# A change to a kernel

A Trainium2 kernel in Tile. Each change is traced through the code before it is run; then its result is given, and at the end why.

## The inputs

From the reference program:

~~~python
D_MODEL = 1024
BATCH = 1
SEQ = 1024
DEPTH = 2
N_MIXERS = 2
BLK = 128
ROPE_THETA = 500000.0
EPS = 1e-6
NEG_INF = -1e30
DILATED_GROUPS = ((128, 1), (512, 4), (2048, 16))
A_N_GROUPS = len(DILATED_GROUPS)
A_HEAD_DIM = 128
A_HEADS = D_MODEL // A_HEAD_DIM
A_WIDTH = A_HEADS * A_HEAD_DIM
A_ROT = A_HEAD_DIM // 4
A_QKV = 3 * A_N_GROUPS * A_WIDTH
A_IN = A_QKV + A_WIDTH
B_HEADS = 8
B_HEAD_DIM = 64
B_WIDTH = B_HEADS * 2 * B_HEAD_DIM
B_ROT = B_HEAD_DIM // 4
B_IN = 4 * B_WIDTH
N_A_LAYERS = (DEPTH + 1) // 2
N_B_LAYERS = DEPTH // 2
kernel_name = "hybrid_dilated_diff_gated_trunk"
_drawn_inputs = setup_inputs
def setup_inputs(seed: int = 0) -> dict:
    key = jax.random.key(seed)
    ks = jax.random.split(key, 10)
    f32 = jnp.float32
    x = jax.random.normal(ks[0], (BATCH, SEQ, D_MODEL), f32)
    a_norm = 1.0 + 0.02 * jax.random.normal(ks[1], (N_A_LAYERS, D_MODEL), f32)
    a_w_in = jax.random.normal(ks[2], (N_A_LAYERS, D_MODEL, A_IN), f32) * D_MODEL ** -0.5
    a_w_out = jax.random.normal(ks[3], (N_A_LAYERS, A_WIDTH, D_MODEL), f32) * A_WIDTH ** -0.5
    b_norm = 1.0 + 0.02 * jax.random.normal(ks[4], (N_B_LAYERS, D_MODEL), f32)
    b_w_in = jax.random.normal(ks[5], (N_B_LAYERS, D_MODEL, B_IN), f32) * D_MODEL ** -0.5
    b_lambda = 0.1 * jax.random.normal(ks[6], (N_B_LAYERS, 4, B_HEAD_DIM), f32)
    b_subln = 1.0 + 0.02 * jax.random.normal(ks[7], (N_B_LAYERS, 2 * B_HEAD_DIM), f32)
    b_w_out = jax.random.normal(ks[8], (N_B_LAYERS, B_WIDTH, D_MODEL), f32) * B_WIDTH ** -0.5
    final_norm = 1.0 + 0.02 * jax.random.normal(ks[9], (D_MODEL,), f32)
    return {"x": x, "a_norm": a_norm, "a_w_in": a_w_in, "a_w_out": a_w_out,
            "b_norm": b_norm, "b_w_in": b_w_in, "b_lambda": b_lambda,
            "b_subln": b_subln, "b_w_out": b_w_out, "final_norm": final_norm}
def setup_inputs(seed=0):
    import zlib
    import numpy as np
    out = dict(_drawn_inputs(seed))
    spreads = {}
    factors = {'a_norm': 8.0, 'b_norm': 3.839, 'b_subln': 7.499, 'final_norm': 2.85}
    for name, (base, spread) in spreads.items():
        noise = np.random.default_rng([zlib.crc32(name.encode()), seed]).standard_normal(out[name].shape)
        drawn = base * np.exp(spread * noise) if base else spread * noise
        out[name] = __import__('jax').numpy.asarray(drawn.astype(out[name].dtype))
    for name, factor in factors.items():
        out[name] = (out[name] * factor).astype(out[name].dtype)
    return out
~~~

## The kernel

This version passes the check below. Parts that the changes do not touch are left out, as marked.

~~~python
import heapq
import math
from collections import deque
from contextlib import ExitStack
import concourse.bass as bass
import concourse.tile as tile
from concourse import mybir
from concourse._compat import with_exitstack
FT = mybir.dt.float32
FR = mybir.dt.float32r
AF = mybir.ActivationFunctionType
OP = mybir.AluOpType
AX = mybir.AxisListType
D = 1024
# ... lines 15 to 21 stand in the diff
SHUF_B = [i + 8 if i < 8 else i - 8 if i < 16 else i for i in range(32)]
LAM_INIT = 0.8 - 0.6 * math.exp(-0.3)
K8 = ((0, 1, 2, 3), (4, 5, 6, 7))
def half(t, h):
    return t[:, h * 512:(h + 1) * 512]
def tok_order(ap, g):
    if g == 0:
        return ap
    return ap.rearrange("p (l r) -> p r l", r=4 * g)
def group_view(t, g, h):
    if g == 0:
        return half(t, h)
    return t.rearrange("p (r h l) -> p h r l", r=4 * g, h=2)[:, h]
def wcols(w, width, start, n, ks):
    return bass.AP(tensor=w.tensor, offset=w.offset + ks[0] * 128 * width + start,
                   ap=[[width, 128], [128 * width, len(ks)], [1, n]])
class Program:
    def __init__(self, ctx, tc, ins, out):
        self.tc, self.nc, self.i, self.out = tc, tc.nc, ins, out
        nc = self.nc
        sb = ctx.enter_context(tc.tile_pool(name="slots", bufs=1))
        dr = ctx.enter_context(tc.tile_pool(name="scratch", bufs=1, space=bass.MemoryType.DRAM))
        ctx.enter_context(tc.manual_schedule())
        cst = sb.tile([128, 512], FT, name="cst")
# ... lines 46 to 51 stand in the diff
        self.ident, self.mask, self.mask2 = cst[:, 0:128], cst[:, 128:384], cst[:, 384:512]
# ... lines 53 to 59 stand in the diff
        self.w_d = [dr.tile([3, 2, S], FT, name=f"wd{p}") for p in range(4)]
# ... lines 61 to 68 stand in the diff
        if self.psum_ctx:
            self.psum_ctx.close()
        self.psum_ctx = ExitStack()
        ps = self.psum_ctx.enter_context(self.tc.tile_pool(name="psum", bufs=1, space=bass.MemoryType.PSUM))
        self.banks = {n: [ps.tile([128, 512 * b], FT, name=f"{n}{i}") for i in range(c)] for n, (c, b) in shapes.items()}
    def bank(self, name):
        t = self.banks[name]
        return t[self.ring("bank_" + name, len(t))]
    def ring(self, name, n):
        c = self.count[name] = self.count.get(name, -1) + 1
        return c % n
    def take(self, dt=FT):
        self.free -= 1
# ... lines 82 to 125 stand in the diff
                for h in (2 * p, 2 * p + 1):
                    add1(ai, 10240, (g * 24 + h) * 128)
                    add1(ai, 10240, (g * 24 + 8 + h) * 128)
            if p < 3:
                add1(ai, 10240, 9216 + 256 * p)
                add1(ai, 10240, 9216 + 256 * p + 128)
            else:
                add(ai, 10240, [(9216 + 256 * p, 256)], 8)
        tail(self.i["a_w_out"])
        for p in range(4):
            add(bi, 4096, [(2048 + 256 * p, 256)], 8)
            for h in (2 * p, 2 * p + 1):
                add1(bi, 4096, h * 128)
                if h < 7:
                    add1(bi, 4096, 1024 + h * 128)
                    add1(bi, 4096, 3072 + h * 128)
                else:
                    add(bi, 4096, [(1024 + h * 128, 128), (3072 + h * 128, 128)], 8)
        tail(self.i["b_w_out"])
# ... lines 145 to 155 stand in the diff
                self.dma.dma_start(dst[:, b], ap)
            self.raw[c].append(s)
    def split_piece(self, c, j):
        if c >= len(self.chunks) or j >= 2 * len(self.chunks[c][0]):
            return
        part, h = divmod(j, 2)
        _, nk, w = self.chunks[c][0][part]
        if h == 0:
            self.hi[c].append(self.take(FR))
            self.lo[c].append(self.take(FR))
        n = nk * w // 2
        self.split(*(t[c][part][:, h * n:(h + 1) * n] for t in (self.raw, self.hi, self.lo)))
        if h == 1:
            self.give(self.raw[c][part])
    def split(self, raw, hi, lo):
        self.nc.scalar.activation(hi, raw, AF.Copy)
        self.nc.vector.tensor_sub(lo, raw, hi.bitcast(FT))
# ... lines 173 to 181 stand in the diff
        self.at += 1
        if self.at == n:
            self.give(*self.hi.pop(self.c), *self.lo.pop(self.c))
        self.tick()
    def w(self, k, c0, n):
        parts = self.chunks[self.c][0]
        p = 0
        while k >= parts[p][1]:
            k -= parts[p][1]
            p += 1
        o = k * parts[p][2] + c0
        return (self.hi[self.c][p][:, o:o + n], self.lo[self.c][p][:, o:o + n])
    def mm3(self, out, a, b, first, last):
        mm = self.nc.tensor.matmul
        mm(out, lhsT=a[0], rhs=b[0], start=first, stop=False)
        mm(out, lhsT=a[0], rhs=b[1], start=False, stop=False)
        mm(out, lhsT=a[1], rhs=b[0], start=False, stop=last)
    def pbank(self):
        return self.bank("pp")
    def hnr(self, k, sel):
        return [sel(t[:, k, :]) for t in self.hn]
    def t_unit(self, c0, h, evac, *args):
        b = self.pbank()
        for q in range(2):
            for k in range(4 * q, 4 * q + 4):
                self.mm3(b, self.w(k, c0, 128), self.hnr(k, lambda t: half(t, h)), k == 0, k == 7)
            if q:
                evac(b, h, *args)
            self.end_slot()
    def t_chunk(self, evac, *args):
        self.begin_chunk()
        for h in range(2):
            self.t_unit(0, h, evac, *args)
    def v_block(self, t, g, b):
        if g == 0:
            return t[:, b * 128:(b + 1) * 128]
        if g == 1:
            c, n = divmod(b, 2)
            return half(t, n).rearrange("p (l c) -> p c l", c=4)[:, c]
        return t.rearrange("p (l r) -> p r l", r=8)[:, b]
    def v_chunk(self, g, before=None):
        self.begin_chunk()
        vs = [self.take(), self.take()]
        for b in range(8):
            if before:
                before(b)
            if b % 2 == 0:
                bank = self.pbank()
            for k in range(8):
                self.mm3(bank[:, (b % 2) * 256:(b % 2) * 256 + 256], self.hnr(k, lambda t: self.v_block(t, g, b)),
                         self.w(k, 0, 256), k == 0, k == 7)
            if b % 2:
                self.nc.scalar.activation(half(vs[b // 4], b % 4 // 2), bank, AF.Copy)
            self.end_slot()
        return vs
    def rstd(self, src, i, n, junk, **kw):
        nc = self.nc
        ss = self.sm["ss"][:, i:i + 1] if n == D else self.sm["os"][:, i:i + 1]
        nc.scalar.activation(junk, src, AF.Square, accum_out=ss, **kw)
        nc.gpsimd.tensor_scalar(ss, ss, 1.0 / n, EPS, op0=OP.mult, op1=OP.add)
        nc.gpsimd.tensor_tensor(ss, ss, self.sm["mhalf"], op=OP.pow)
        return ss
    def norm_a(self, src, i, gain, dst):
        rs = self.rstd(src, i, D, dst)
        self.nc.vector.scalar_tensor_tensor(dst, src, rs, gain, op0=OP.mult, op1=OP.mult)
    def norm_b(self, xn, i):
        nc = self.nc
        for q in range(2):
            b = self.bank("tt")
            for k in range(4):
                c = (4 * q + k) * 128
                nc.tensor.transpose(b[:, k * 128:(k + 1) * 128], xn[:, c:c + 128], self.ident)
            hi, lo = (t[:, 4 * q:4 * q + 4, i * 128:(i + 1) * 128] for t in self.hn)
            bv = b.rearrange("p (k n) -> p k n", k=4)
            nc.scalar.activation(hi, bv, AF.Copy)
            nc.vector.tensor_sub(lo, bv, hi.bitcast(FT))
    def x_rows(self, t, i, c0=0, n=D):
        return bass.AP(tensor=t.tensor, offset=t.offset + i * 128 * D + c0, ap=[[D, 128], [1, n]])
    def row_bcast(self, t, n, offset=0):
# ... lines 261 to 279 stand in the diff
                before = self.start_tile if p == 0 and g == 0 else None
                c = dict(p=p, g=g, left=2 * (4 if g < 2 else 2), s1=2 * (4 if g < 2 else 2))
                c["v"] = self.v_chunk(g, before)
                for hh in range(2):
                    q, k = self.take(), self.take()
                    self.t_chunk(self.rope_a, q, g)
                    self.t_chunk(self.rope_a, k, g)
                    e = dict(c=c, hh=hh, q=q, k=k, left=4 if g < 2 else 2, U=None, U_all=self.U)
                    if hh == 0:
                        c["st"] = self.sm["st"][:, 32 * self.ring("st", 3):][:, :32]
                    for u in range(e["left"]):
                        self.units.append((0.75 if g < 2 else 0.87, self.a_s1, (e, u)))
            zt = [self.take(), self.take()]
            self.zt = zt
            self.U_zt = (self.U, zt)
            self.pend[p] = (self.U, zt)
            if p < 3:
                for hh in range(2):
                    self.t_chunk(self.z_a, zt[hh])
# ... lines 299 to 314 stand in the diff
            n = (stat * 2 + hh) * 8 + b
            return st[:, n:n + 1]
        nblk = 2 if g < 2 else 4
        wid = 512 // nblk
        spans = []
        for j in range(nblk):
            b = nblk * u + j
            if g == 2:
                spans.append((j * 128, 128, b * 128, self.mask2))
            elif (b > 0 if g == 0 else b % 2):
                spans.append((j * 256, 256, (b - 1) * 128, self.mask))
            else:
                spans.append((j * 256 + 128, 128, b * 128, self.mask[:, 128:]))
        for j, (o, n, k0, m) in enumerate(spans):
            b = nblk * u + j
            nc.tensor.matmul(bank[:, o:o + n], lhsT=q[:, b * 128:(b + 1) * 128], rhs=k[:, k0:k0 + n],
                             start=True, stop=True)
        for j, (o, n, k0, m) in enumerate(spans):
            b = nblk * u + j
            nc.vector.tensor_tensor_reduce(P[:, o:o + n], bank[:, o:o + n], m, op0=OP.add, op1=OP.max,
                                           scale=1.0, scalar=-3e38, accum_out=col(0, b))
        for j, (o, n, k0, m) in enumerate(spans):
            b = nblk * u + j
            nc.vector.tensor_scalar_mul(nb[:, j:j + 1], col(0, b), -SCALE_A)
            nc.scalar.activation(P[:, o:o + n], P[:, o:o + n], AF.Exp, bias=nb[:, j:j + 1], scale=SCALE_A,
# ... lines 340 to 365 stand in the diff
        bank = self.bank("uu")
        nblk = len(spans)
        for j, (o, n, k0, m) in enumerate(spans):
            for x in range(0, n, 128):
                kb = (k0 + x) // 128
# ... lines 371 to 376 stand in the diff
        if g == 0:
            nc.vector.tensor_copy(U[:, u * 256:(u + 1) * 256], bank[:, :256])
        elif g == 1:
            nc.vector.tensor_copy(U.rearrange("p (n l c) -> p c n l", n=2, c=4)[:, u],
                                  bank[:, :256].rearrange("p (n l) -> p n l", n=2))
        else:
            nc.vector.tensor_copy(U.rearrange("p (l r) -> p r l", r=8)[:, 4 * u:4 * u + 4],
                                  bank.rearrange("p (r l) -> p r l", r=4))
        self.inflight -= 1
        c["left"] -= 1
        if c["left"] == 0:
            self.give(*c["v"])
    def a_stats(self, c):
        nc, g, p = self.nc, c["g"], c["p"]
        bank = self.bank("tt")
        s = self.take()
        nc.tensor.transpose(bank[:32, :128], c["st"], self.ident)
        nc.vector.tensor_copy(s[:32, :128], bank[:32, :128])
        d = self.stat_d[p]
        self.dma.dma_start(s_out(d, d.offset + g * 4 * S, [[128, 32], [1, 128]]), s[:32, :128])
        self.give(s)
        if g == 2:
            self.later(2, self.a_weights1, p)
    def a_weights1(self, p):
        s, r = self.take(), self.take()
        cm = s[:16, :768].rearrange("p (g s n) -> p g s n", g=3, s=2)
        d = self.stat_d[p]
        self.dma.dma_start(cm[:, 0], s_out(d, d.offset, [[128, 16], [2 * S, 2], [1, 128]]))
        for g in (1, 2):
            n = 32 // g
            for st in range(2):
                for hh in range(2):
                    self.dma.dma_start(r[hh * 8:hh * 8 + 8, (g * 2 + st) * 128:][:, :128].rearrange("p (r l) -> p r l", l=n),
                                       s_out(d, d.offset + ((g * 2 + st) * 2 + hh) * S, [[n, 8], [256 // g, 4 * g], [1, n]]))
        self.later(2, self.a_weights2, p, s, cm, r)
    def a_weights2(self, p, s, cm, r):
        nc = self.nc
        s2 = r
        for g in (1, 2):
            for st in range(2):
                nc.vector.tensor_copy(cm[:, g, st].rearrange("p (l r) -> p l r", r=4 * g),
                                      r[:16, (g * 2 + st) * 128:][:, :128].rearrange("p (r l) -> p l r", r=4 * g))
# ... lines 419 to 424 left out
        nc.scalar.activation(s2[:16, :384], s2[:16, :384], AF.Exp, scale=SCALE_A)
# ... lines 426 to 429 left out
        nc.vector.scalar_tensor_tensor(e, e, 0.5, Z[:, None, :].to_broadcast([16, 3, 128]), op0=OP.mult, op1=OP.mult)
        d = self.w_d[p]
        self.dma.dma_start(s_out(d, d.offset, [[128, 16], [2 * S, 3], [1, 128]]), e)
        self.give(s, s2)
        self.later(2, self.a_combine1, p, 0)
    def a_combine1(self, p, hh):
        W = []
        for g in range(3):
            s = self.take()
            self.dma.dma_start(s, self.row_bcast(self.w_d[p], S, (g * 2 + hh) * S))
            W.append(s)
        self.later(2, self.a_combine2, p, hh, W, 0)
    def a_combine2(self, p, hh, W, step):
        nc = self.nc
        U, zt = self.pend[p]
        U = [U[g, hh] for g in range(3)]
        z = zt[hh]
        if step < 3:
            nc.vector.tensor_mul(U[step], U[step], W[step])
            self.give(W[step])
        elif step == 3:
            nc.vector.tensor_add(U[0], U[0], U[1])
        elif step == 4:
            nc.vector.tensor_add(U[0], U[0], U[2])
            self.give(U[1], U[2])
        else:
            nc.vector.tensor_mul(z, U[0], z)
            self.give(U[0])
            self.y_done(0, 2 * p + hh, z)
            if hh == 0:
                self.a_combine1(p, 1)
            return
        self.later(1, self.a_combine2, p, hh, W, step + 1)
# ... lines 463 to 512 stand in the diff
                                     bs[j // 2][:, (j % 2) * 256:][:, :256])
            if i % 4 == 3:
                for j in range(4):
# ... lines 516 to 531 stand in the diff
        nc.scalar.activation(q1[0:64], f[0:64], AF.Copy)
        nc.scalar.activation(q2[64:128], f[64:128], AF.Copy)
        nc.vector.tensor_sub(q1[64:128], f[0:64], q1[0:64].bitcast(FT))
        nc.vector.tensor_sub(q2[0:64], f[64:128], q2[64:128].bitcast(FT))
    def put_k(self, f, h, dst):
        nc = self.nc
        k1, k2, kl = (half(d, h) for d in dst)
        nc.scalar.activation(k1[0:64], f[0:64], AF.Copy)
        nc.scalar.activation(k2[64:128], f[64:128], AF.Copy)
        nc.scalar.activation(k1[64:128], f[0:64], AF.Copy)
        nc.scalar.activation(k2[0:64], f[64:128], AF.Copy)
# ... lines 543 to 549 stand in the diff
            for hh in range(2):
                h = 2 * p + hh
# ... lines 552 to 578 stand in the diff
        pair = self.banks["ss"][br]
        q, kh, kl = e["q"][br], e["k"][br], e["k"][2]
        r0 = 64 * br
        for x in range(pc):
            o = pair[:, x * 512:x * 512 + w]
            nc.tensor.matmul(o, lhsT=q[:, i * 128:i * 128 + 128], rhs=kh[:, x * w:x * w + w],
                             start=True, stop=False)
            nc.tensor.matmul(o, lhsT=q[r0:r0 + 64, i * 128:i * 128 + 128],
# ... lines 587 to 593 stand in the diff
            src, dst = pair[:, :w], P[:, :w]
        else:
            src = pair.rearrange("p (x n) -> p x n", x=2)[:, :, :w]
            dst = P[:, :n].rearrange("p (x n) -> p x n", x=2)
        nc.vector.tensor_reduce(mx, src, AX.X if pc == 1 else AX.XY, OP.max)
# ... lines 599 to 653 stand in the diff
        for j in range(4):
            nc.tensor.transpose(bank[:, j * 128:(j + 1) * 128], on[:, j * 128:(j + 1) * 128], self.ident)
# ... lines 656 to 666 stand in the diff
        for i in range(2):
            x_in[i] = self.take()
            self.dma.dma_start(x_in[i], self.x_rows(I["x"], i))
            if i == 0:
                self.dma.dma_start(self.cst, I["cst"])
                self.gain = self.take()
                self.dma.dma_start(self.gain, self.row_bcast(I["a_norm"], D))
                self.load_chunk(0)
        for i in range(2, 8):
            x_in[i] = self.take()
            self.dma.dma_start(x_in[i], self.x_rows(I["x"], i))
        self.tab = [self.take(), self.take()]
        for t, n in zip(self.tab, ("cos_a", "sin_a")):
# ... lines 680 to 688 stand in the diff
                xn[i] = self.take()
                self.norm_a(x_in[i], i, self.gain, xn[i])
                self.give(x_in[i])
                if i == 7:
                    self.give(self.gain)
        def nb(i):
            if i < 8:
                self.norm_b(xn[i], i)
                self.give(xn[i])
        na(0)
        na(1)
        nb(0)
        for j in range(4):
            self.split_piece(0, j)
        def start_tile(b):
            na(b + 2)
# ... lines 705 to 711 stand in the diff
        def done_a(i, x1):
            self.dma.dma_start(self.x1_d[i], x1)
            xb[i] = self.take()
            self.norm_a(x1, i, gain_b, xb[i])
            self.give(x1)
            if i >= 2:
                self.norm_b(xb[i - 2], i - 2)
                self.give(xb[i - 2])
# ... lines 720 to 735 stand in the diff
        nc.vector.tensor_scalar_mul(self.sm["sub"], self.sm["sub"], 0.5 * (1.0 - LAM_INIT))
        lam = self.sm["lam"]
        pr = s[:, :256].rearrange("p (a b d) -> p a b d", a=2, b=2)
        m = s[:, 256:384].rearrange("p (a d) -> p a d", a=2)
        nc.vector.tensor_mul(m, pr[:, :, 0], pr[:, :, 1])
        nc.vector.tensor_reduce(lam[:, 0:2], m, AX.X, OP.add)
        nc.scalar.activation(lam[:, 0:2], lam[:, 0:2], AF.Exp)
        nc.vector.tensor_sub(lam[:, 2:3], lam[:, 1:2], lam[:, 0:1])
        nc.vector.tensor_scalar_add(lam[:, 3:4], lam[:, 2:3], -LAM_INIT)
        self.nlam = lam[:, 3:4]
# ... lines 746 to 752 stand in the diff
            o = self.take()
            self.norm_a(x2, i, gain_f, o)
            self.dma.dma_start(self.x_rows(self.out, i), o)
            self.give(x2, o)
        def load_x1(dst, i, c0):
            self.dma.dma_start(dst, self.x1_d[i, :, c0:c0 + 256])
        self.out_proj(load_x1, done_b)
        self.give(gain_f)
        self.psum_ctx.close()
        assert self.free == N_SLOTS
def s_out(d, offset, ap):
    return bass.AP(tensor=d.tensor, offset=offset, ap=ap)
# ... lines 765 to 767 left out
_INS = ["x", "a_norm", "a_w_in", "a_w_out", "b_norm", "b_w_in", "b_lambda", "b_subln", "b_w_out", "final_norm"]
_OUT = ((1, S, D), "float32")
# ... lines 770 to 789 left out
def kernel(**inputs):
# ... lines 791 to 799 left out
    for name, v in data.items():
        a = _np.ascontiguousarray(v)
        arrays[f"in_{name}_dram"] = a
        args[name] = nc.dram_tensor(f"in_{name}_dram", a.shape, _mybir.dt.from_np(a.dtype), kind="ExternalInput").ap()
    out = nc.dram_tensor("out_0_dram", _OUT[0], _mybir.dt.from_np(_np.dtype(_OUT[1])), kind="ExternalOutput").ap()
# ... lines 805 to 808 left out
~~~

## The check

Each version is built for the chip and then run in the instruction-level simulator with its race detector on. The run must end, and the outputs must be finite and agree with the reference within bounds. A version can fail by a data race, a semaphore race, a deadlock, NaN or inf, wrong values, a read of memory that it has not written, or a refusal by the build. The simulator fills memory that was never written with NaN and refuses most reads of bytes that still belong to an earlier tile. Tile gives a tile its slot at its first write; tiles of one tag take their slots in the order in which the code first writes them, while other ready work may be reordered; a deadlock over slots is found when the kernel is built.

## Change 1, to the kernel above

~~~diff
--- before.py
+++ after.py
@@ -15,7 +15,8 @@
 S = 1024
 EPS = 1e-6
 NEG = -1e30
-N_SLOTS = 34
+N_SLOTS = 30
+N_HALVES = 8
 SCALE_A = 128 ** -0.5
 SCALE_B = 64 ** -0.5
 SHUF_A = [(i + 16) % 32 for i in range(32)]
@@ -46,6 +47,7 @@
         small = sb.tile([128, 512], FT, name="small")
         self.hn = [sb.tile([128, 8, S], FR, name=f"hn{i}") for i in range(2)]
         self.sb, self.free, self.low = sb, N_SLOTS, N_SLOTS
+        self.hfree, self.hlow, self.halves = N_HALVES, N_HALVES, []
         self.count = {}
         self.psum_ctx = None
         self.cst = cst
@@ -53,7 +55,7 @@
         at = 0
         self.sm = {}
         for n, w in (("mhalf", 1), ("sub", 1), ("lam", 4), ("ss", 8), ("nb", 32), ("st", 96),
-                     ("mx", 8), ("l", 16), ("rl", 16), ("co", 8), ("os", 8), ("sc", 8)):
+                     ("mx", 16), ("l", 16), ("rl", 16), ("co", 8), ("os", 8), ("junk", 128)):
             self.sm[n] = small[:, at:at + w]
             at += w
         self.stat_d = [dr.tile([3, 2, 2, S], FT, name=f"sd{p}") for p in range(4)]
@@ -61,8 +63,9 @@
         self.y_d = [[dr.tile([128, S], FT, name=f"yd{l}{h}") for h in range(6)] for l in range(2)]
         self.x1_d = dr.tile([8, 128, D], FT, name="x1d")
         self.t = self.seq = 0
-        self.tasks, self.pieces, self.units = [], [], deque()
-        self.inflight, self.limit = 0, 3
+        self.tasks, self.units = [], deque()
+        self.pieces = {"T": deque(), "V": deque()}
+        self.inflight, self.limit, self.reserve = 0, 4, 0
         self.credit, self.rate = 0.0, 0.8
         self.dma = nc.sync
     def psum(self, **shapes):
@@ -82,44 +85,59 @@
         self.low = min(self.low, self.free)
         assert self.free >= 0
         return self.sb.tile([128, 1024], dt, name=f"slot{self.ring('slot', 1 << 30)}", tag="slot", bufs=N_SLOTS)
+    def take_half(self):
+        if not self.hfree:
+            return self.take()
+        self.hfree -= 1
+        self.hlow = min(self.hlow, self.hfree)
+        t = self.sb.tile([128, 512], FT, name=f"half{self.ring('half', 1 << 30)}", tag="half", bufs=N_HALVES)
+        self.halves.append(t)
+        return t
     def give(self, *ss):
-        self.free += len(ss)
+        for s in ss:
+            if any(s is h for h in self.halves):
+                self.halves = [h for h in self.halves if h is not s]
+                self.hfree += 1
+            else:
+                self.free += 1
     def later(self, lag, fn, *a):
         self.seq += 1
         heapq.heappush(self.tasks, (self.t + lag, self.seq, fn, a))
-    def piece(self, lag, cost, fn, *a):
-        self.seq += 1
-        heapq.heappush(self.pieces, (self.t + lag, self.seq, cost, fn, a))
+    def piece(self, kind, lag, cost, fn, *a):
+        self.pieces[kind].append((self.t + lag, cost, fn, a))
     def tick(self):
         self.t += 1
         while self.tasks and self.tasks[0][0] <= self.t:
             _, _, fn, a = heapq.heappop(self.tasks)
             fn(*a)
         self.credit = min(self.credit + self.rate, 2.5)
-        while self.credit > 0:
-            if self.pieces and self.pieces[0][0] <= self.t:
-                _, _, cost, fn, a = heapq.heappop(self.pieces)
-            elif self.units and self.inflight < self.limit:
-                cost, fn, a = self.units.popleft()
-                self.inflight += 1
-            else:
-                break
+        for kind in "TV":
+            q = self.pieces[kind]
+            if q and q[0][0] <= self.t and self.credit > 0:
+                _, cost, fn, a = q.popleft()
+                self.credit -= cost
+                fn(*a)
+        if self.units and self.inflight < self.limit and self.free >= self.reserve and self.credit > 0:
+            cost, fn, a = self.units.popleft()
+            self.inflight += 1
             self.credit -= cost
             fn(*a)
     def busy(self):
-        return self.tasks or self.pieces or self.units
+        return self.tasks or self.pieces["T"] or self.pieces["V"] or self.units
     def make_chunks(self):
         ai, bi = self.i["a_w_in"], self.i["b_w_in"]
         L = []
+        def parts(w, width, ranges, kss):
+            n = len(ranges) * ranges[0][1]
+            return [([wcols(w, width, c, m, ks) for c, m in ranges], len(ks), n) for ks in kss]
         def add(w, width, ranges, slots, kss=K8):
-            n = len(ranges) * ranges[0][1]
-            L.append(([([wcols(w, width, c, m, ks) for c, m in ranges], len(ks), n) for ks in kss], slots))
+            L.append((parts(w, width, ranges, kss), slots, len(kss)))
         def add1(w, width, start):
-            L.append(([([wcols(w, width, start, 128, range(8))], 8, 128)], 4))
+            L.append(([([wcols(w, width, start, 128, range(8))], 8, 128)], 4, 1))
         def tail(w):
-            for j in range(4):
+            for j in range(3):
                 add(w, D, [(256 * j, 256)], 8, ((0, 1, 2, 3), (4, 5)))
-            add(w, D, [(0, 1024)], 8, ((6,), (7,)))
+            L.append((parts(w, D, [(768, 256)], ((0, 1, 2, 3), (4, 5))) + parts(w, D, [(0, 1024)], ((6,), (7,))), 16, 2))
         for p in range(4):
             for g in range(3):
                 add(ai, 10240, [(((g * 3 + 2) * 8 + 2 * p) * 128, 256)], 8)
@@ -145,11 +163,13 @@
         self.chunks = L
         self.raw, self.hi, self.lo = {}, {}, {}
         self.c = -1
-    def load_chunk(self, c):
+    def load_chunk(self, c, rest=False):
         if c >= len(self.chunks):
             return
-        self.raw[c], self.hi[c], self.lo[c] = [], [], []
-        for aps, nk, w in self.chunks[c][0]:
+        parts, _, first = self.chunks[c]
+        if not rest:
+            self.raw[c], self.hi[c], self.lo[c] = [], [], []
+        for aps, nk, w in parts[first:] if rest else parts[:first]:
             s = self.take()
             dst = s[:, :nk * w].rearrange("p (k b n) -> p b k n", k=nk, b=len(aps))
             for b, ap in enumerate(aps):
@@ -173,9 +193,13 @@
     def begin_chunk(self):
         self.c += 1
         self.at = 0
-        self.load_chunk(self.c + 2)
+        self.load_chunk(self.c + 1, True)
+        if self.chunks[self.c][1] < 8:
+            self.load_chunk(self.c + 2)
     def end_slot(self):
         n = self.chunks[self.c][1]
+        if n >= 8 and self.at == n // 2 - 2:
+            self.load_chunk(self.c + 2)
         nxt = 2 * len(self.chunks[self.c + 1][0]) if self.c + 1 < len(self.chunks) else 0
         for j in range(self.at * nxt // (n - 1), (self.at + 1) * nxt // (n - 1)):
             self.split_piece(self.c + 1, j)
@@ -261,19 +285,22 @@
         return bass.AP(tensor=t.tensor, offset=t.offset + offset, ap=[[0, 128], [1, n]])
     def rope_a(self, bank, h, dst, g):
         nc = self.nc
-        sh = half(self.sh, self.ring("sh", 2))[0:32]
+        tmp = self.take_half()
+        sh = tmp[0:32, :512]
         nc.vector.stream_shuffle(sh, bank[0:32], SHUF_A)
         nc.scalar.activation(group_view(dst, g, h), tok_order(bank, g), AF.Copy)
         nc.vector.tensor_mul(sh, sh, half(self.tab[1], h)[0:32])
         d = group_view(dst[0:32], g, h)
         nc.vector.tensor_mul(d, tok_order(bank[0:32], g), tok_order(half(self.tab[0], h)[0:32], g))
         nc.vector.tensor_add(d, d, tok_order(sh, g))
+        self.give(tmp)
     def z_a(self, bank, h, zt):
         nc = self.nc
         d = half(zt, h)
         nc.scalar.activation(d, bank, AF.Tanh, scale=0.5)
         nc.vector.scalar_tensor_tensor(d, d, 1.0, bank, op0=OP.add, op1=OP.mult)
     def layer_a(self):
+        self.projected = False
         for p in range(4):
             self.U = {}
             for g in range(3):
@@ -299,16 +326,16 @@
             else:
                 self.rate = 1.2
                 self.begin_chunk()
+                self.reload_y(0)
                 for h in range(2):
                     for hh in range(2):
                         self.t_unit(128 * hh, h, self.z_a, zt[hh])
-                    self.load_y(0, h)
     def a_s1(self, e, u):
         nc, c = self.nc, e["c"]
         g, hh = c["g"], e["hh"]
         q, k = e["q"], e["k"]
         bank = self.bank("ss")
-        P = half(self.Pr[self.ring("pr", 4) // 2], self.count["pr"] % 2)
+        P = self.take_half()
         nb = self.sm["nb"][:, 4 * self.ring("nb", 8):][:, :4]
         st = c["st"]
         def col(stat, b):
@@ -340,26 +367,27 @@
                                  accum_out=col(1, b))
         c["s1"] -= 1
         if c["s1"] == 0:
-            self.piece(3, 0.2, self.a_stats, c)
+            self.piece("T", 3, 0.2, self.a_stats, c)
         if u == (3 if g < 2 else 1):
             self.give(q, k)
-        self.piece(2, 0.44, self.a_s2, e, u, P, spans)
+        self.piece("T", 3, 0.44, self.a_s2, e, u, P, spans)
     def a_s2(self, e, u, P, spans):
         nc = self.nc
         bank = self.bank("tt")
-        PT = half(self.PTr[self.ring("ptr", 4) // 2], self.count["ptr"] % 2)
+        PT = self.take_half()
         lo = min(o for o, *_ in spans)
         for o, n, k0, m in spans:
             for x in range(o, o + n, 128):
                 nc.tensor.transpose(bank[:, x:x + 128], P[:, x:x + 128], self.ident)
         if lo:
-            nc.vector.tensor_copy(PT[:, lo:], bank[:, lo:])
+            nc.vector.tensor_copy(PT[:, lo:512], bank[:, lo:])
         elif spans[1][0] == 384:
             nc.vector.tensor_copy(PT[:, :256], bank[:, :256])
-            nc.vector.tensor_copy(PT[:, 384:], bank[:, 384:])
+            nc.vector.tensor_copy(PT[:, 384:512], bank[:, 384:])
         else:
-            nc.scalar.activation(PT, bank, AF.Copy)
-        self.piece(2, 0.8, self.a_s3, e, u, PT, spans)
+            nc.scalar.activation(PT[:, :512], bank, AF.Copy)
+        self.give(P)
+        self.piece("V", 2, 0.8, self.a_s3, e, u, PT, spans)
     def a_s3(self, e, u, PT, spans):
         nc, c = self.nc, e["c"]
         g, hh = c["g"], e["hh"]
@@ -371,6 +399,7 @@
                 nc.tensor.matmul(bank[:, j * 128:(j + 1) * 128],
                                  lhsT=c["v"][kb // 4][:, (kb % 4) * 256 + hh * 128:][:, :128],
                                  rhs=PT[:, o + x:o + x + 128], start=x == 0, stop=x + 128 == n)
+        self.give(PT)
         if e["U"] is None:
             e["U"] = e["U_all"][g, hh] = self.take()
         U = e["U"]
@@ -463,50 +492,66 @@
     def y_done(self, l, h, y):
         if h < 6:
             self.dma.dma_start(self.y_d[l][h], y)
+            self.stored.add((l, h))
             self.give(y)
+        elif not self.projected:
+            self.later(1, self.y_done, l, h, y)
         else:
-            hi, lo = self.y[h] = self.take(FR), self.take(FR)
             for q in range(2):
-                self.split(half(y, q), half(hi, q), half(lo, q))
-            self.give(y)
-    def load_y(self, l, h):
-        raw = [self.take() for _ in range(3)]
-        for j in range(6):
-            self.dma.dma_start(half(raw[j // 2], j % 2), half(self.y_d[l][j], h))
-        for j in range(6):
-            self.y[j] = [t[:, j, :] for t in self.hn]
-            self.split(half(raw[j // 2], j % 2), *(half(t, h) for t in self.y[j]))
-        self.give(*raw)
+                self.later(q, self.put_y, q, y, h, q * 512, q == 1)
+    def reload_y(self, l):
+        self.back = set()
+        for h in range(2):
+            for j in range(6):
+                self.later(4 * h + (4 if h == 0 else 2) + j // 2, self.load_y, l, h, j)
+    def load_y(self, l, h, j):
+        if (l, j) not in self.stored or not self.hfree:
+            self.later(1, self.load_y, l, h, j)
+            return
+        raw = self.take_half()
+        self.dma.dma_start(raw[:, :512], half(self.y_d[l][j], h))
+        self.later(2, self.put_y, h, raw, j)
+    def put_y(self, h, raw, j, o=0, free=True):
+        self.y[j] = [t[:, j, :] for t in self.hn]
+        self.back.add((h, j))
+        self.split(raw[:, o:o + 512], *(half(t, h) for t in self.y[j]))
+        if free:
+            self.give(raw)
     def yr(self, h, i):
         return [t[:, i * 128:(i + 1) * 128] for t in self.y[h]]
     def out_proj(self, load_x, done):
         nc = self.nc
+        self.projected = True
+        while any((0, j) not in self.back for j in range(6)):
+            self.tick()
         part = []
+        def heads_0_5(j, i):
+            b = self.pbank()[:, :256]
+            for h in range(6):
+                self.mm3(b, self.yr(h, i), self.w(h, 0, 256), h == 0, h == 5)
+            d = part[j][i // 4][:, (i % 4) * 256:][:, :256]
+            nc.vector.tensor_add(d, d, b)
+            self.end_slot()
         for j in range(4):
             self.begin_chunk()
             part.append([self.take(), self.take()])
             for i in range(8):
                 load_x(part[j][i // 4][:, (i % 4) * 256:][:, :256], i, 256 * j)
-            for i in range(8):
-                b = self.pbank()[:, :256]
-                for h in range(6):
-                    self.mm3(b, self.yr(h, i), self.w(h, 0, 256), h == 0, h == 5)
-                d = part[j][i // 4][:, (i % 4) * 256:][:, :256]
-                nc.vector.tensor_add(d, d, b)
-                self.end_slot()
+            if j < 3:
+                for i in range(8):
+                    assert all((i // 4, h) in self.back for h in range(6))
+                    heads_0_5(j, i)
         self.rate = 9.0
-        self.limit = 4
         while self.busy():
             self.tick()
-        self.begin_chunk()
         for i in range(8):
+            heads_0_5(3, i)
             x1 = self.take()
             bs = []
             for n in range(2):
                 b = self.pbank()
                 for h in (6, 7):
-                    wk = [half(t[self.c][h - 6], n) for t in (self.hi, self.lo)]
-                    self.mm3(b, self.yr(h, i), wk, h == 6, h == 7)
+                    self.mm3(b, self.yr(h, i), [half(t[self.c][h - 4], n) for t in (self.hi, self.lo)], h == 6, h == 7)
                 bs.append(b)
             for j in range(4):
                 nc.vector.tensor_add(x1[:, 256 * j:256 * j + 256], part[j][i // 4][:, (i % 4) * 256:][:, :256],
@@ -516,16 +561,16 @@
                     self.give(part[j][i // 4])
             done(i, x1)
             self.end_slot()
-        for h in (6, 7):
-            self.give(*self.y.pop(h))
     def rope_b(self, bank, h, evac, dst):
         nc = self.nc
-        f, sh = half(self.f, self.ring("f", 2)), half(self.sh, self.ring("shb", 2))
+        ft, st = self.take_half(), self.take_half()
+        f, sh = ft[:, :512], st[:, :512]
         nc.vector.stream_shuffle(sh, bank, SHUF_B)
         nc.vector.tensor_mul(f, bank, half(self.tab[0], h))
         nc.vector.tensor_mul(sh, sh, half(self.tab[1], h))
         nc.vector.tensor_add(f, f, sh)
         evac(f, h, dst)
+        self.give(ft, st)
     def put_q(self, f, h, dst):
         nc = self.nc
         q1, q2 = half(dst[0], h), half(dst[1], h)
@@ -543,7 +588,8 @@
         nc.vector.tensor_sub(kl[0:64], f[0:64], k1[0:64].bitcast(FT))
         nc.vector.tensor_sub(kl[64:128], f[64:128], k2[64:128].bitcast(FT))
     def layer_b(self):
-        self.limit, self.rate, self.inflight = 2, 1.4, 0
+        self.projected = False
+        self.limit, self.rate, self.inflight, self.reserve = 4, 1.3, 0, 3
         for p in range(4):
             vc = dict(left=16)
             vc["v"] = self.v_chunk(0, self.b_start if p == 0 else None)
@@ -552,27 +598,28 @@
                 q = [self.take(FR), self.take(FR)]
                 self.t_chunk(self.rope_b, self.put_q, q)
                 k = [self.take(FR) for _ in range(3)]
-                e = dict(h=h, hh=hh, q=q, k=k, vc=vc, ons={})
+                e = dict(h=h, hh=hh, q=q, k=k, vc=vc, left=8, on=[None, None], done=[0, 0])
                 if h < 7:
                     self.t_chunk(self.rope_b, self.put_k, k)
                     e["z"] = self.take()
                     self.t_chunk(self.z_a, e["z"])
                 else:
                     e["z"] = self.take()
+                    self.reserve = 4
                     self.begin_chunk()
+                    self.reload_y(1)
                     for x in range(2):
                         self.t_unit(0, x, self.rope_b, self.put_k, k)
                         self.t_unit(128, x, self.z_a, e["z"])
-                        self.load_y(1, x)
-                for i in range(8):
-                    self.units.append((self.b_cost(i), self.b_s1, (e, i, 0, None)))
+                for i in (7, 0, 6, 1, 5, 2, 4, 3):
+                    self.units.append((2 * self.b_cost(i), self.b_s1, (e, i, 0, None)))
     def b_cost(self, i):
         n = (i + 1) * 128
         return 0.45 if n < 256 else 2 * n * 0.216 / 512
     def b_s1(self, e, i, br, un):
         nc = self.nc
         if un is None:
-            un = dict(P=[None, None], r=self.ring("unit", 4))
+            un = dict(P=[None, None], r=self.ring("unit", 8))
         n = (i + 1) * 128
         pc = 1 if n <= 512 else 2
         w = n // pc
@@ -587,7 +634,7 @@
                              rhs=kl[r0:r0 + 64, x * w:x * w + w], start=False, stop=True)
         last = pair[:, (pc - 1) * 512 + w - 128:(pc - 1) * 512 + w]
         nc.vector.tensor_add(last, last, self.mask[:, 128:])
-        P = un["P"][br] = self.take()
+        P = un["P"][br] = self.take() if i > 3 else self.take_half()
         r = un["r"] * 2 + br
         mx, l = self.sm["mx"][:, r:r + 1], self.sm["l"][:, r:r + 1]
         if pc == 1:
@@ -599,55 +646,65 @@
         nc.vector.tensor_scalar_mul(mx, mx, -SCALE_B)
         nc.scalar.activation(dst, src, AF.Exp, bias=mx, scale=SCALE_B, accum_out=l)
         if br == 0:
-            self.piece(0, self.b_cost(i), self.b_s1, e, i, 1, un)
+            self.b_s1(e, i, 1, un)
             return
-        l2, rl = self.sm["l"][:, r - 1:r + 1], self.sm["rl"][:, r - 1:r + 1]
+        self.later(1, self.b_mix, e, i, un)
+    def b_mix(self, e, i, un):
+        nc = self.nc
+        n, r = (i + 1) * 128, 2 * un["r"]
+        l2, rl = self.sm["l"][:, r:r + 2], self.sm["rl"][:, r:r + 2]
         co = self.sm["co"][:, un["r"]:un["r"] + 1]
         nc.vector.reciprocal(rl, l2)
         nc.vector.tensor_scalar(co, rl[:, 1:2], l2[:, 0:1], self.nlam, op0=OP.mult, op1=OP.mult)
-        a = un["P"][0]
-        nc.vector.scalar_tensor_tensor(a[:, :n], P[:, :n], co, a[:, :n], op0=OP.mult, op1=OP.add)
-        self.give(P)
-        if i == 7:
+        a, b = un["P"]
+        nc.vector.scalar_tensor_tensor(a[:, :n], b[:, :n], co, a[:, :n], op0=OP.mult, op1=OP.add)
+        self.give(b)
+        e["left"] -= 1
+        if not e["left"]:
             self.give(*e["q"], *e["k"])
-        un["aT"] = None
-        self.piece(2, 0.11 * min(4, i + 1), self.b_s2, e, i, un, 0)
+        self.piece("T", 2, 0.11 * min(4, i + 1), self.b_s2, e, i, un, 0)
     def b_s2(self, e, i, un, x):
         nc = self.nc
         if x == 0:
-            un["aT"] = self.take()
+            un["aT"] = self.take() if i > 3 else self.take_half()
         m = min(4, i + 1 - 4 * x)
         bank = self.bank("tt")
         for j in range(m):
             nc.tensor.transpose(bank[:, j * 128:(j + 1) * 128], un["P"][0][:, (4 * x + j) * 128:][:, :128], self.ident)
         nc.scalar.activation(un["aT"][:, x * 512:x * 512 + m * 128], bank[:, :m * 128], AF.Copy)
         if i >= 4 and x == 0:
-            self.piece(1, 0.11 * (i - 3), self.b_s2, e, i, un, 1)
+            self.pieces["T"].appendleft((self.t + 1, 0.11 * (i - 3), self.b_s2, (e, i, un, 1)))
         else:
             self.give(un["P"][0])
-            self.piece(1, 0.22 * (i + 1), self.b_s3, e, i, un)
+            self.piece("V", 2, 0.22 * (i + 1), self.b_s3, e, i, un)
     def b_s3(self, e, i, un):
         nc = self.nc
         v = e["vc"]["v"]
-        o = self.banks["uu"][0][:, (i % 4) * 128:(i % 4) * 128 + 128]
+        c = self.ring("o", 4)
+        o = self.banks["uu"][0][:, c * 128:c * 128 + 128]
         for j in range(i + 1):
             nc.tensor.matmul(o, lhsT=un["aT"][:, j * 128:(j + 1) * 128],
                              rhs=v[j // 4][:, (j % 4) * 256 + e["hh"] * 128:][:, :128], start=j == 0, stop=j == i)
         self.give(un["aT"])
-        if i % 4 == 0:
-            e["on"] = self.take()
-        on = e["on"][:, (i % 4) * 128:(i % 4) * 128 + 128]
-        rl = self.sm["rl"][:, 2 * un["r"]:2 * un["r"] + 1]
-        rs = self.rstd(o, un["r"], 128, on, scale=rl)
-        sc = self.sm["sc"][:, un["r"]:un["r"] + 1]
-        nc.gpsimd.tensor_mul(sc, rs, rl)
-        nc.vector.tensor_scalar_mul(on, o, sc)
+        if e["on"][i // 4] is None:
+            e["on"][i // 4] = self.take_half()
+        on = e["on"][i // 4][:, (i % 4) * 128:(i % 4) * 128 + 128]
+        nc.vector.tensor_copy(on, o)
         self.inflight -= 1
         e["vc"]["left"] -= 1
         if e["vc"]["left"] == 0:
             self.give(*v)
-        if i % 4 == 3:
-            self.piece(2, 0.44, self.b_s4, e, i // 4, e["on"])
+        self.later(1, self.b_norm, e, i, un, on)
+    def b_norm(self, e, i, un, on):
+        rl = self.sm["rl"][:, 2 * un["r"]:2 * un["r"] + 1]
+        rs = self.rstd(on, un["r"], 128, self.sm["junk"], scale=rl)
+        self.nc.gpsimd.tensor_mul(rs, rs, rl)
+        self.later(1, self.b_on, e, i, on, rs)
+    def b_on(self, e, i, on, rs):
+        self.nc.vector.tensor_scalar_mul(on, on, rs)
+        e["done"][i // 4] += 1
+        if e["done"][i // 4] == 4:
+            self.piece("T", 1, 0.44, self.b_s4, e, i // 4, e["on"][i // 4])
     def b_s4(self, e, x, on):
         nc = self.nc
         bank = self.bank("tt")
@@ -656,11 +713,12 @@
         z = half(e["z"], x)
         nc.vector.scalar_tensor_tensor(z, bank, self.sm["sub"], z, op0=OP.mult, op1=OP.mult)
         self.give(on)
-        if x == 1:
+        e["halves"] = e.get("halves", 0) + 1
+        if e["halves"] == 2:
             self.y_done(1, e["h"], e["z"])
     def run(self):
         nc, I = self.nc, self.i
-        self.pend, self.y = {}, {}
+        self.pend, self.y, self.stored = {}, {}, set()
         self.make_chunks()
         self.psum(pp=(2, 1), ss=(2, 1), tt=(2, 1), uu=(2, 1))
         x_in = {}
@@ -680,9 +738,6 @@
             self.dma.dma_start(t[0:32], I[n])
         nc.vector.memset(self.sm["mhalf"], -0.5)
         self.load_chunk(1)
-        self.sh = self.take()
-        self.Pr = [self.take(), self.take()]
-        self.PTr = [self.take(), self.take()]
         xn = {}
         def na(i):
             if i < 8:
@@ -705,7 +760,7 @@
             nb(b + 1)
         self.start_tile = start_tile
         self.layer_a()
-        self.give(*self.tab, self.sh)
+        self.give(*self.tab)
         gain_b = self.take()
         self.dma.dma_start(gain_b, self.row_bcast(I["b_norm"], D))
         xb = {}
@@ -720,16 +775,16 @@
         def load_x0(dst, i, c0):
             self.dma.dma_start(dst, self.x_rows(I["x"], i, c0, 256))
         self.out_proj(load_x0, done_a)
-        self.give(*self.Pr, *self.PTr, gain_b)
+        self.give(gain_b)
         def b_start(b):
-            if b < 2:
-                self.norm_b(xb[6 + b], 6 + b)
-                self.give(xb[6 + b])
+            if b in (3, 5):
+                i = 6 if b == 3 else 7
+                self.norm_b(xb[i], i)
+                self.give(xb[i])
         self.b_start = b_start
         self.tab = [self.take(), self.take()]
         for t, n in zip(self.tab, ("cos_b", "sin_b")):
             self.dma.dma_start(t, I[n])
-        self.sh, self.f = self.take(), self.take()
         s = self.take()
         self.dma.dma_start(s[:, :256], self.row_bcast(I["b_lambda"], 256))
         self.dma.dma_start(self.sm["sub"], bass.AP(tensor=I["b_subln"].tensor, offset=I["b_subln"].offset, ap=[[1, 128], [1, 1]]))
@@ -746,7 +801,7 @@
         self.give(s)
         self.psum(pp=(2, 1), ss=(2, 2), tt=(1, 1), uu=(1, 1))
         self.layer_b()
-        self.give(*self.tab, self.sh, self.f)
+        self.give(*self.tab)
         gain_f = self.take()
         self.dma.dma_start(gain_f, self.row_bcast(I["final_norm"], D))
         def done_b(i, x2):
~~~

### Trace

1. Hunks in order.
- Slots 34→30, new tag `half` (8 × [128,512] fp32).
- `small`: `mx` 8→16, `sc` dropped, `junk` 128.
- Scheduler: two piece queues, `reserve`, limit 4.
- `take_half`, `give` by identity.
- Chunks: `first` count, last two tail chunks merged (16 slots, 4 parts); `load_chunk(rest)`; later load point.
- `rope_a`, `a_s1`, `a_s2`, `a_s3`: `sh`, `P`, `PT` from halves.
- `y_done`, `reload_y`, `load_y`, `put_y`: y of all eight heads split into `hn`.
- `out_proj`: column block 3 merged with heads 6, 7.
- `rope_b`, `layer_b`: halves, unit order 7,0,6,1,5,2,4,3.
- `b_s1`…`b_s4`: ring `unit` 8, `b_mix`, `b_norm`, `b_on`, ring `o` on `uu`.
- `run`: fixed scratch removed, `b_start` moved to b = 3, 5.

2. Space. Before 34 × 4 KiB = 136 KiB; after 30 × 4 + 8 × 2 = 136 KiB. `small` columns: 1+1+4+8+32+96+16+16+16+8+8+128 = 334 of 512. With r in 0..7, `r*2+br` reaches 15, inside 16; `co`, `os` reach 7. All fit.

3. Moved `b_start`: is `hn` read before `norm_b` writes it? `v_chunk(0, …)` calls `before(b)` and then reads token block b. `done_a` wrote tiles 0..5 (`norm_b(xb[i - 2], i - 2)` for i = 2..7). Tile 6 is written at b = 3 and read at b = 6; tile 7 at b = 5, read at b = 7. Both writes are traced ahead of their reads.

4. Does `norm_b` in `done_a` destroy y of heads 6, 7, now in `hn[:, 6]`, `hn[:, 7]`? At trip i it writes token tile i−2 of all eight k. Trip i reads `yr(h, i)` for h 0..7 only at tile i, through `heads_0_5(3, i)` and the (6, 7) loop. Later trips read tiles above i. Tile i−2 is dead when overwritten.

5. Does `put_y` overwrite `hn` while projections need it? Layer A last chunk has 4 `t_unit`s of 2 slots: h=0 ends ticks 1–4, h=1 ticks 5–8, counted from `reload_y`. Lags: h=0 gives 4, 4, 5, 5, 6, 6; h=1 gives 4+2+j//2 = 6, 6, 7, 7, 8, 8. `put_y` follows 2 ticks later: h=0 at tick 6 or after, writing columns 0:512, last read before tick 4. h=1 at tick 8 or after; tick 8 fires in `end_slot` after the last matmuls. Layer B has the same shape: x=0 ticks 1–4, x=1 ticks 5–8. Heads 6, 7 are held by `elif not self.projected`. Tile orders the writes behind the traced reads.

6. `self.stored` holds `(l, h)` only after the store DMA is traced, and `load_y` tests `(l, j)`, so the DRAM read follows its write. `not self.hfree` postpones. The loop `while any((0, j) not in self.back …)` ticks until half 0 is back. The assert at j=0, i=4 needs half 1: loads are due by tick 8, puts by tick 10, and i=4 comes at tick 12 or later. Two ticks of slack exist for a half shortage, more for j=4, 5 none beyond that. Halves held then: up to 4 units in flight with about one half each in layer A, plus raw halves for 2 ticks each, with four loads due at tick 6 alone. That is tight against 8; in layer B small units hold two P halves and `on` holds two more. The assert cannot be settled without a full schedule.

7. Chunk bookkeeping. Merged chunk m has `first` = 2. Parts 0, 1 load at `at == 2` of chunk m−2 (n=8); parts 2, 3 at `begin_chunk` of m−1 through `load_chunk(self.c + 1, True)`. Splits in m−1: nxt = 8, n−1 = 7; at=0 covers j 0, at=6 covers 6..7, at=7 asks 8, refused by `j >= 2 * len(...)`. `raw[c]` has 4 entries by then. For ordinary chunks `parts[first:]` is empty. Chunk m runs 8 × 2 `end_slot` = 16; at `at == 6` it loads m+2. m+1 was loaded in m−1 at `at == 2`; its 4 pieces split over `at*4//15`, the last at at=14. `w(h, 0, 256)` for h ≤ 5 stays in parts 0, 1; `h - 4` gives parts 2, 3 for heads 6, 7. `begin_chunk` count per tail is 4, matching 4 chunks. Indices agree.

8. Heads 6, 7 at the final loop: `while self.busy()` drains tasks including `put_y` q=0, 1, so `self.y[6]`, `self.y[7]` exist and both halves are written. `give(y)` happens only for q == 1.

9. `take_half` fallback returns a 1024-wide tile. Uses are cut: `[:, :512]`, `PT[:, lo:512]`, `P[:, :w]` with i ≤ 3 giving w ≤ 512, `aT` m*128 ≤ 512, `on` up to 512. `give` finds no match in `halves` and credits `free`. Counts balance for the final assert, since halves are credited separately.

10. Slot order: every half is written right after the take, except `ft, st`, where `sh` (st) is written before `f` (ft); both counted, so two slots are free. `on` is first written by the copy at once. `hfree` counts gives only after the last reader is traced: `give(P)` after transposes, `give(PT)` after matmuls, `give(on)` after `b_s4`. No slot wait points forward. `assert self.free >= 0` remains: the removed fixed tiles returned 5 slots in layer A (net 29→30) and 2 in layer B (32→30, small P, aT, `on` moved to halves; y hi/lo removed). Limit 4 with `reserve` 3 admits a unit taking 2 P slots. The peak depends on the whole schedule and stays open.

11. Ring `unit` of 8 against `inflight` ≤ 4: `rl` of unit r is read in `b_norm` one tick after `b_s3`, `os` in `b_on` two ticks after. Reuse needs 8 later starts at one per tick with at most 4 in flight; both queues are FIFO, so units finish in order. Unit n+8 starts only after n+4 finished, four or more ticks after n. Safe by two ticks.

12. `b_s1` br=1 now follows br=0 directly, on `banks["ss"][br]`, separate tiles. `q`, `k` are given after 8 `b_mix` calls, each after its unit's score matmuls. `aT` taken at x=0; `appendleft` keeps x=1 next. `uu` region c: `start=j == 0` clears the bank's bits, yet each group is traced whole and copied out by `tensor_copy(on, o)`, so no open group is hit. The Trainium skill's "PSUM — Partial Sum Buffer" states that bits, not data, are cleared.

13. Values: `rstd(on, …, junk, scale=rl)` sums (on·rl)²; `rs*rl` scales `on`, as before. Operands of the GpSimd ops are SBUF. `b_s4` waits for `done == 4` per half, `y_done` for both halves. `a_stats` in queue T uses one `st` ring slot of 3, unchanged.

14. Weighing. No data fault was found in the printed lines. The open risks are the trace-time asserts of steps 6 and 10, which would refuse the build. The riskiest new access is `put_y` writing `hn` half 1, closed by lag `4 * h + 2 + j // 2` plus 2, tick 8 at the earliest. A pass is expected, with refusal the second outcome.

Verdict before the run: it passes the check (chance of passing: 66 in 100).

### Result

The version passed the check.

## Why change 1 passed

A near version produced NaN or inf:

~~~text
NonfiniteError: yd15_85 has 65536 nan elements, 100%
~~~

From that version to this one:

~~~diff
--- before.py
+++ after.py
@@ -493,4 +493,5 @@
         if h < 6:
             self.dma.dma_start(self.y_d[l][h], y)
+            self.stored.add((l, h))
             self.give(y)
         elif not self.projected:
@@ -500,8 +501,12 @@
                 self.later(q, self.put_y, q, y, h, q * 512, q == 1)
     def reload_y(self, l):
+        self.back = set()
         for h in range(2):
             for j in range(6):
-                self.later(4 * h + 2 + j // 2, self.load_y, l, h, j)
+                self.later(4 * h + (4 if h == 0 else 2) + j // 2, self.load_y, l, h, j)
     def load_y(self, l, h, j):
+        if (l, j) not in self.stored or not self.hfree:
+            self.later(1, self.load_y, l, h, j)
+            return
         raw = self.take_half()
         self.dma.dma_start(raw[:, :512], half(self.y_d[l][j], h))
@@ -509,4 +514,5 @@
     def put_y(self, h, raw, j, o=0, free=True):
         self.y[j] = [t[:, j, :] for t in self.hn]
+        self.back.add((h, j))
         self.split(raw[:, o:o + 512], *(half(t, h) for t in self.y[j]))
         if free:
@@ -517,4 +523,6 @@
         nc = self.nc
         self.projected = True
+        while any((0, j) not in self.back for j in range(6)):
+            self.tick()
         part = []
         def heads_0_5(j, i):
@@ -532,4 +540,5 @@
             if j < 3:
                 for i in range(8):
+                    assert all((i // 4, h) in self.back for h in range(6))
                     heads_0_5(j, i)
         self.rate = 9.0
@@ -710,5 +719,5 @@
     def run(self):
         nc, I = self.nc, self.i
-        self.pend, self.y = {}, {}
+        self.pend, self.y, self.stored = {}, {}, set()
         self.make_chunks()
         self.psum(pp=(2, 1), ss=(2, 1), tt=(2, 1), uu=(2, 1))
~~~

The weakest place is the reload of y from the DRAM scratch `y_d`. `reload_y(1)` is scheduled at the start of the last input-projection chunk of layer B, 24 ticks after the units of head 5 are queued (8 for the `v_chunk` of p = 3, then 4 each for q, k and z of head 6 and q of head 7), and the units run only as credit allows, so its store in `y_done` can still lie ahead.

The near version ran `load_y` on a fixed lag, `4 * h + 2 + j // 2`, with no test. Its message names `yd15_85`, which is `y_d[1][5]`: layer 1, head 5, the last head stored. 65536 = 128 × 512, one `half` of that tile, 100% NaN. The load was traced before the store, so Tile had no earlier write to order it behind, and the simulator fills unwritten memory with NaN.

The rule comes from the code: program order at trace time defines the dependency. The passing version adds `self.stored.add((l, h))` after the store and `if (l, j) not in self.stored or not self.hfree:` in `load_y`, which retries a tick later. A postponed load could then leave `hn` holding projection inputs when `heads_0_5` reads it; `while any((0, j) not in self.back for j in range(6))` holds `out_proj` until half 0 is back, and the assert covers half 1. On a chip the near version would likely read stale DRAM (not run).

The trace in hindsight. Step 6 decided it by naming the `stored` guard; step 14 still ranked the `hn` overwrite as riskiest, while the near run shows the reload was. Step 6's "Two ticks of slack" holds: the assert at i=4 follows 8 + 4 = 12 ticks, at which a put due at tick 12 has already run, so the loads due at tick 8 may slip to 10. The clause that follows it, "more for j=4, 5", is wrong as written: j=4, 5 are the loads due at tick 8 and have just those two ticks, while j=2, 3 have three and j=0, 1 have four. The count also ignores delay from `stored` itself, which `while any(...)` absorbs. Step 8's "drains" and step 11's FIFO argument hold. The pass settles both open asserts of steps 6 and 10.

To carry over. When a reload from a DRAM scratch tile is moved onto a timed callback, check that the store to that same tile is traced before it on every schedule, by a flag or by queuing the callback from the code that traced the store, rather than by a fixed lag from an unrelated event, and that the consumers of the reload wait for it in turn.
